# A change to a kernel

A Trainium2 kernel in raw Bass. Each change is traced through the code before it is run; then its result is given, and at the end why.

## The inputs

From the reference program:

~~~python
D_MODEL = 1024
BATCH = 1
SEQ = 256
DEPTH = 2
HEAD_DIM = 64
ATTN_WIDTH = D_MODEL // 2
N_Q_HEADS = ATTN_WIDTH // HEAD_DIM
N_KV_HEADS = 2
GQA_GROUP = N_Q_HEADS // N_KV_HEADS
KV_WIDTH = N_KV_HEADS * HEAD_DIM
WINDOW = 128
BLOCK = 128
N_BUCKETS = 32
MAX_DISTANCE = 128
SSM_GROUP_CH = 16
SSM_WIDTH = D_MODEL // 2
SSM_GROUPS = SSM_WIDTH // SSM_GROUP_CH
SSM_STATE = 64
DT_MIN = 1e-3
DT_MAX = 1e-1
N_BRANCHES = 2
IN_COLS = ATTN_WIDTH + 2 * KV_WIDTH + SSM_WIDTH + N_BRANCHES * D_MODEL
D_FF = 2816
N_EXPERTS = 8
TOP_K = 2
D_FF_EXPERT = 3584
N_DENSE = (DEPTH + 1) // 2
N_MOE = DEPTH // 2
PLE_DIM = 256
DEEPNORM_ALPHA = (2 * DEPTH) ** 0.25
DEEPNORM_BETA = (8 * DEPTH) ** -0.25
LN_EPS = 1e-5
NEG_INF = -1e30
kernel_name = "hybrid_swa_s5_moe_deepnorm"
~~~

The reference program's inputs, by name, type and shape:

~~~text
x: float32 [1, 256, 1024]
p: float32 [2, 1, 256, 256]
rel_bias: float32 [32, 8]
w_in: float32 [2, 1024, 3328]
attn_sinks: float32 [2, 8]
ssm_lambda_re: float32 [2, 32, 64]
ssm_lambda_im: float32 [2, 32, 64]
ssm_log_dt: float32 [2, 32]
ssm_b_re: float32 [2, 32, 64, 16]
ssm_b_im: float32 [2, 32, 64, 16]
ssm_c_re: float32 [2, 32, 16, 64]
ssm_c_im: float32 [2, 32, 16, 64]
ssm_d: float32 [2, 512]
w_glu: float32 [2, 512, 512]
b_glu: float32 [2, 512]
w_branch_attn: float32 [2, 512, 1024]
w_branch_ssm: float32 [2, 512, 1024]
w_out: float32 [2, 1024, 1024]
ln1_g: float32 [2, 1024]
ln1_b: float32 [2, 1024]
ffn_w_gate_up: float32 [1, 1024, 5632]
ffn_w_down: float32 [1, 2816, 1024]
moe_router: float32 [1, 1024, 8]
moe_w_gate_up: float32 [1, 8, 1024, 7168]
moe_w_down: float32 [1, 8, 3584, 1024]
ple_w_proj: float32 [2, 256, 1024]
ple_w_gate: float32 [2, 1024, 1024]
ln2_g: float32 [2, 1024]
ln2_b: float32 [2, 1024]
~~~

## The kernel

This version passes the check below. Parts that the changes do not touch are left out, as marked.

~~~python
from contextlib import ExitStack
import numpy as np
import concourse.bass as bass
from concourse import mybir
F32 = mybir.dt.float32
F32R = mybir.dt.float32r
I32 = mybir.dt.int32
U32 = mybir.dt.uint32
ALU = mybir.AluOpType
ACT = mybir.ActivationFunctionType
AX = mybir.AxisListType.X
P = 128
D = 1024
SEQ = 256
DEPTH = 2
KD = D // P
NB = SEQ // P
HEADS, HD, BUCKETS = 8, 64, 32
AW = 512
KA = AW // P
SG, SCH, SST = 32, 16, 64
ST = SG * SST // P
# ... lines 23 to 60 left out
def program(nc, x, xT_in, pT_in, relb, hot_in, const_in, sinks, lre_in, lim_in, ldt_in, b_in, c_in,
# ... lines 62 to 64 left out
    with ctx:
# ... lines 66 to 81 left out
        small = place("small", [P, 40, 32])
# ... lines 83 to 90 left out
        bias = place("bias", [P, HEADS, SEQ])
        phase = place("phase", [P, 2, 2, 4, SEQ])
        bmat = place("bmat", [P, DEPTH, 2, 4, P])
        cmat = place("cmat", [P, 2, DEPTH * ST, 32])
        ptm = place("ptm", [P, 2, 512])
# ... lines 96 to 134 left out
        def cut(n, *dims, reset=None):
            if reset is not None:
# ... lines 137 to 145 left out
        qT = cut(4 * SEQ, 4)
# ... lines 147 to 150 left out
        lg = cut(4 * SEQ, 4)
        pr = cut(8 * P, 8)
# ... lines 153 to 163 stand in the diff
        assert at[0] <= ARENA
        craw = cut(2 * DEPTH * ST * 32, 2, reset=0)
        relb_sb = cut(HEADS * P, HEADS)
        hot_sb = cut(BIAS_W)
        rows = arena[:, PROBS_AT:PROBS_AT + HEADS * BIAS_W].rearrange("p (h m) -> p h m", h=HEADS)
        def sm(i, n=32, j=0):
            return small[:, i, j:j + n]
        (LRE, LIM, LDT, DT, RR, TH, K1, K2, SN, SH, CS, NR, NI, DEN, CRE, CIM) = range(16)
        PWR, PWI = 16, 24
        sm_d, sm_hb = sm(32, 8), sm(33, 8)
# ... lines 174 to 180 stand in the diff
        selm = small[:, 39, 0:16].rearrange("p (a b) -> p a b", a=2)
        oh = small[:, 33, 8:24].rearrange("p (a b) -> p a b", a=2)
        topf = small[:, 32, 8:24].rearrange("p (a b) -> p a b", a=2)
        gts = sm(35, 6, 20)
        cnt = sm(36, 2, 12)
        psum = ctx.enter_context(nc.psum_tensor("psum", [P, 8, 512], F32))
        bank = [psum[:, i, :] for i in range(8)]
# ... lines 188 to 197 left out
        prep_in, const_dma, x_dma, bias_dma = sem("prep_landed"), sem("const_landed"), sem("x_landed"), sem("bias_moved")
        angle_dma, table_dma, xT_dma = sem("state_parameters_landed"), sem("bias_tables_landed"), sem("transposed_input_landed")
        powers_ready, bias_banks = sem("powers_ready"), (7, 6, 5, 4)
        bias_ps, bias_row, bias_out = sem("bias_row_ready"), sem("bias_row_copied"), sem("bias_row_stored")
# ... lines 202 to 204 left out
        params_ready, phase_ready, phase_used = sem("params_ready"), sem("phase_ready"), sem("phase_used")
# ... lines 206 to 208 left out
        rot_ready, rot_used, xs_ready, y_full, y_free = (sem("rotated_back"), sem("rotated_back_used"), sem("states_ready"),
                                                         sem("y_full"), sem("y_free"))
# ... lines 211 to 214 left out
        soft_in, soft_exp, probs = sem("logits_ready"), sem("exp_ready"), sem("probs_ready")
# ... lines 216 to 227 left out
        def arrived(eng, u):
            eng.wait_ge(landed[u % RING], 16 * (u // RING + 1))
# ... lines 230 to 241 left out
        def make_hi(eng, u, laps=0):
            n = split_index(u)
            eng.wait_ge(landed[u % RING], 16 * (u // RING + 1) + laps * 16)
            if n >= SPLIT:
                eng.wait_ge(halves_used, n - SPLIT + 1 + laps * RING)
            eng.activation(wh[:, u % SPLIT, :], ring[:, u % RING, :], ACT.Copy).then_inc(hi_ready, 1)
        def make_lo(eng, u, laps=0):
            eng.wait_ge(hi_ready, split_index(u) + 1 + laps * RING)
            eng.tensor_tensor(wl[:, u % SPLIT, :], ring[:, u % RING, :], wh[:, u % SPLIT, :].bitcast(F32),
                              ALU.subtract).then_inc(lo_ready, 1)
        class Chain:
            def __init__(self, eng, s):
                self.eng, self.sem, self.n, self.base = eng, s, 0, 0
            def link(self, ins):
# ... lines 256 to 261 stand in the diff
            def krows(w, k, n=2):
# ... lines 263 to 270 stand in the diff
            yield krows(w_pp[l], 0)
            yield from (krows(w_pg[l], k) for k in range(0, KD, 2))
        @block.sync
        def _(sp):
            for row, src in ((LDT, ldt_in), (LIM, lim_in), (LRE, lre_in)):
                sp.dma_start(small[:, row, :], src).then_inc(angle_dma, 16)
# ... lines 277 to 290 left out
            def small_loads():
                for dst, src in ((bmat[:].rearrange("p a b c d -> p (a b c d)"), b_in), (craw.rearrange("p a b -> p (a b)"), c_in),
                                 (sm_d, d_in), (sm_hb, bglu_in), (sink, sinks)):
                    sp.dma_start(dst, src).then_inc(prep_in, 16)
                sp.dma_start(cst[:], const_in[:, :]).then_inc(const_dma, 16)
            def skew_bias():
                sp.wait_ge(bias_row, HEADS)
# ... lines 298 to 300 left out
                sp.dma_start(bias[:], flat.rearrange("h (q m) -> q h m", m=BIAS_W - 1)[:, :, 0:SEQ]).then_inc(bias_dma, 16)
# ... lines 302 to 339 left out
            sp.wait_ge(unit_used, DEPTH * PLAIN_UNITS)
# ... lines 341 to 367 left out
        def _(pe):
# ... lines 369 to 386 left out
            def bias_rows(turn):
                if turn == 0:
                    pe.wait_ge(table_dma, 32)
                for n, b in enumerate(bias_banks):
                    h = 4 * turn + n
                    if turn:
                        pe.wait_ge(bias_row, h - 3)
# ... lines 394 to 396 left out
            for l in range(DEPTH):
                U, G = l * (DENSE_UNITS + FFN_UNITS), l * GEMM_GROUPS
                state = {"u": U, "g": G}
                if l:
                    pe.wait_ge(xT_ready, 4)
                def project(kind):
                    u, g = state["u"], state["g"]
                    w = slot(u, KD)
                    arrived(pe, u)
                    b = open_group(g)
                    for t in range(2):
                        for q, m in ((0, HD), (HD, HD)) if kind == "kv" else ((0, P),):
                            for k in range(KD):
                                mm = pe.matmul(b[q:q + m, t * SEQ:(t + 1) * SEQ], w[:, k, t * m:(t + 1) * m], xT[:, k, :],
                                               start=(k == 0), stop=(k == KD - 1))
                    mm.then_inc(g_full, 1)
                    state["g"] += 1
                    if kind == "kv":
                        b = open_group(g + 1)
                        for t in range(NB):
                            for k in range(KD):
                                mm = pe.matmul(b[:, t * P:(t + 1) * P], xT[:, k, t * P:(t + 1) * P], w[:, k, P:2 * P],
                                               start=(k == 0), stop=(k == KD - 1))
                        mm.then_inc(g_full, 1)
                        state["g"] += 1
                    pe.drain().then_inc(unit_used, 1)
                    state["u"] += 1
                def input_states(b):
                    if b == 0:
                        pe.wait_ge(u_ready, 2 * (l + 1))
                        pe.wait_ge(prep_in, 80)
                    if 8 * l + b >= 1:
                        pe.wait_ge(bu_free, 8 * l + b)
                    for t in range(2):
                        i = 2 * b + t
                        q, c = 32 * (i % 4), i // 4
                        for ri in range(2):
                            mm = pe.matmul(bank[2 + t][:, ri * SEQ:(ri + 1) * SEQ], bmat[q:q + 32, l, ri, c, :],
                                           uT[q:q + 32, c, :], start=True, stop=True)
                    mm.then_inc(bu_full, 1)
                def output_states(b):
                    c = b // 2
                    if b == 0:
                        pe.wait_ge(params_ready, 1)
                    pe.wait_ge(xs_ready, 2 * (8 * l + b + 1))
                    if b % 2 == 0 and 4 * l + c >= 1:
                        pe.wait_ge(y_free, 4 * l + c)
                    for t in range(2):
                        i = 2 * b + t
                        q = 32 * (i % 4)
                        for ri in range(2):
                            mm = pe.matmul(bank[4][q:q + 32, 0:SEQ], cmat[:, ri, l * ST + i, :],
                                           xs[:, ri, t * SEQ:(t + 1) * SEQ], start=(ri == 0), stop=(ri == 1))
                    mm.then_inc(y_full, 1)
                def scores(i):
                    n, kv = i // 2, i % 2
                    if i == 0:
                        pe.wait_ge(qk_ready, 4 * (l + 1))
                        pe.wait_ge(bias_row, HEADS)
                    if 4 * l + i >= 1:
                        pe.wait_ge(pt_ready, 4 * l + i)
                    keys = SEQ if n else P
                    for j in range(4):
                        h = 4 * kv + j
                        q = HD * (h % 2)
                        mm = pe.matmul(halves(5 + j % 2)[:, j // 2, SEQ - keys:SEQ], qT[q:q + HD, h // 2, n * P:(n + 1) * P],
                                       kT[q:q + HD, kv, 0:keys], start=True, stop=True)
                    mm.then_inc(sc_full, 1)
                def transpose_probs(i):
                    n = i // 2
                    if i == 0:
                        pe.wait_ge(const_dma, 16)
                    pe.wait_ge(probs, 4 * l + i + 1)
                    for j in range(4):
                        for s in range(1 - n, 2):
                            mm = pe.transpose(bank[5 + j // 2][:, (2 * (j % 2) + s) * P:(2 * (j % 2) + s + 1) * P],
                                              lg[:, j, s * P:(s + 1) * P], ident)
                    mm.then_inc(pt_full, 1)
                def attend(i):
                    n, kv = i // 2, i % 2
                    pe.wait_ge(pt_ready, 4 * l + i + 1)
                    if 4 * l + i >= 1:
                        pe.wait_ge(a_ready, 4 * l + i)
                    for j in range(4):
                        blocks = range(1 - n, 2)
                        for s in blocks:
                            mm = pe.matmul(bank[7][HD * (j % 2):HD * (j % 2) + HD, (j // 2) * P:(j // 2 + 1) * P],
                                           vt[:, s - 1 + n, kv * HD:(kv + 1) * HD], pr[:, 2 * j + s, :],
                                           start=(s == blocks[0]), stop=(s == 1))
                    mm.then_inc(av_full, 1)
                project("u")
                if l == 0:
                    bias_rows(0)
                project("u")
# ... lines 491 to 518 stand in the diff
                w = slot(u, KA)
                for m in range(4):
                    if m % 2 == 0:
                        b = open_group(g + m // 2)
                    for k in range(KA):
                        mm = pe.matmul(b[:, (m % 2) * SEQ:(m % 2 + 1) * SEQ], w[:, k, m * P:(m + 1) * P], ga[:, k, :],
                                       start=(k == 0), stop=(k == KA - 1))
# ... lines 526 to 532 stand in the diff
                    arrived(pe, u + i)
                for c in range(KD):
                    b = open_group(g + c)
                    for s, act in ((0, aT), (1, sT)):
# ... lines 537 to 669 left out
            def project(j, o, u, it):
                for kk in (0, 4):
                    pe.wait_ge(lo_ready, split_index(u) + 1 + it * EXPERT_UNITS)
                    for k in range(4):
                        mm = product(bank[HIDDEN_BANKS[j % 2][o]], xgh[:, kk + k, :], xgl[:, kk + k, :], u, 4, k, 0, 512,
                                     kk + k == 0, kk + k == KD - 1)
                    if o and kk:
                        mm.then_inc(h_full, 1)
                        pe.drain().then_inc(halves_used, 1)
                    else:
                        mm.then_inc(halves_used, 1)
                    u += 1
# ... lines 682 to 741 left out
            project(0, 0, order_first[("g", 0)], 0)
            project(0, 1, order_first[("u", 0)], 0)
            project(1, 0, order_first[("g", 1)], 0)
# ... lines 745 to 750 left out
        def _(act):
            act.wait_ge(exp_in, 1)
            act.activation(sm(SN), sm(TH), ACT.Sin).then_inc(exp_out, 1)
            act.activation(sm(SH), sm(TH), ACT.Sin, scale=0.5).then_inc(exp_out, 1)
            def copy_rows(turn):
                for n, b in enumerate(bias_banks):
                    h = 4 * turn + n
                    act.wait_ge(bias_ps, h + 1)
                    act.activation(rows[:, h, :], bank[b][:, 0:BIAS_W], ACT.Copy).then_inc(bias_row, 1)
            for l in range(DEPTH):
                G = l * GEMM_GROUPS
                gate = [0]
                def group(g):
# ... lines 764 to 776 stand in the diff
                        act.wait_ge(av_full, 4 * l + i)
                    n = i // 2
                    for j in range(2):
                        src = bank[5 + j][:, :].rearrange("p (h s n) -> p h s n", h=2, s=2)
                        dst = pr[:, 4 * j:4 * j + 4, :].rearrange("p (h s) n -> p h s n", h=2)
                        ins = act.activation(dst[:, :, 1 - n:, :], src[:, :, 1 - n:, :], ACT.Copy)
                    ins.then_inc(pt_ready, 1)
                def copy_attended(i):
                    n, kv = i // 2, i % 2
                    act.wait_ge(av_full, 4 * l + i + 1)
                    src = bank[7][:, 0:2 * P].rearrange("p (c n) -> p c n", c=2)
                    act.activation(aT[:, 2 * kv:2 * kv + 2, n * P:(n + 1) * P], src, ACT.Copy).then_inc(a_ready, 1)
# ... lines 789 to 794 left out
                for g in (2, 3):
                    src = group(g)
                    act.activation(qT[:, 2 * (g - 2):2 * (g - 1), :], src, ACT.Copy, scale=HD ** -0.5).then_inc(qk_ready, 1)
# ... lines 798 to 801 left out
                act.nop().then_inc(g_free[0], 1)
                act.wait_ge(g_full, G + 6)
# ... lines 804 to 816 stand in the diff
                    ins.then_inc(glu_th, 1)
# ... lines 818 to 823 stand in the diff
                        act.wait_ge(g_full, g + 1)
                        b, q = i // 2, i % 2
                        src = bank[g % 2][:, :].rearrange("p (k n) -> p k n", k=4)
                        act.activation(dst[:, 4 * q:4 * q + 4, b * P:(b + 1) * P], src, ACT.Copy).then_inc(done, 1)
                        if done is xT_ready:
                            act.wait_ge(done, n0 + i + 1)
                            act.nop().then_inc(g_free[g % 2], 1)
                U = l * (DENSE_UNITS + FFN_UNITS) + PLAIN_UNITS
# ... lines 832 to 840 left out
                if l == 1:
                    act.wait_ge(soft_in, 2 * 4 * DEPTH + 1)
                    act.activation(gts[:, 0:2], gts[:, 0:2], ACT.Exp).then_inc(soft_exp, 1)
# ... lines 844 to 849 left out
                for o, b in enumerate(OUT_BANKS):
                    ins = act.activation(pth[:, o, :], bank[b][:, :], ACT.Tanh, scale=0.5)
                ins.then_inc(pg_th, 1)
# ... lines 853 to 946 left out
        def _(pool):
# ... lines 948 to 951 left out
                    pool.wait_ge(ln_used, 2 * n)
                pool.dma_start(lnp[:], ln_in[n]).then_inc(ln_dma, 16)
# ... lines 954 to 1000 stand in the diff
                    pool.dma_start(pT[:], pT_in[1].rearrange("(k p) n -> p k n", p=P)).then_inc(pt_dma, 16)
                else:
# ... lines 1003 to 1007 left out
        def _(dve):
            c = Chain(dve, dve_step)
            link = c.link
            def exp_accurate(dst, src, t1, t2, t3):
                link(dve.tensor_scalar(t1, src, -87.0, 88.0, ALU.max, ALU.min))
                link(dve.tensor_scalar(t2, t1, 1.4426950408889634, 12582912.0, ALU.mult, ALU.add))
                link(dve.tensor_scalar(t2, t2, -12582912.0, None, ALU.add))
                link(dve.scalar_tensor_tensor(out=t1, in0=t2, scalar=-0.693359375, in1=t1, op0=ALU.mult, op1=ALU.add))
                link(dve.scalar_tensor_tensor(out=t1, in0=t2, scalar=2.12194440e-4, in1=t1, op0=ALU.mult, op1=ALU.add))
                link(dve.tensor_scalar(t3, t1, 1 / 5040.0, 1 / 720.0, ALU.mult, ALU.add))
                for co in (1 / 120.0, 1 / 24.0, 1 / 6.0, 0.5, 1.0, 1.0):
                    link(dve.tensor_tensor(t3, t3, t1, ALU.mult))
                    link(dve.tensor_scalar(t3, t3, co, None, ALU.add))
                link(dve.tensor_scalar(t2, t2, 127.0, 8388608.0, ALU.add, ALU.mult))
                link(dve.tensor_copy(t1.bitcast(I32), t2))
                link(dve.tensor_tensor(dst, t3, t1, ALU.mult))
            dve.wait_ge(angle_dma, 48)
            exp_accurate(sm(DT), sm(LDT), sm(NR), sm(NI), sm(DEN))
            link(dve.tensor_tensor(sm(TH), sm(LIM), sm(DT), ALU.mult))
            link(dve.tensor_scalar(sm(K1), sm(TH), 0.15915494309189535, 12582912.0, ALU.mult, ALU.add))
            link(dve.tensor_scalar(sm(K1), sm(K1), -12582912.0, None, ALU.add))
            for part in (6.28125, 1.9340515136718750e-3, 1.2556659146e-06):
                link(dve.scalar_tensor_tensor(out=sm(TH), in0=sm(K1), scalar=-part, in1=sm(TH), op0=ALU.mult, op1=ALU.add))
            dve.tensor_scalar(sm(TH), sm(TH), -3.1415925, 3.1415925, ALU.max, ALU.min).then_inc(exp_in, 1)
            dve.wait_ge(exp_out, 2)
            link(dve.tensor_tensor(sm(CS), sm(SH), sm(SH), ALU.mult))
            link(dve.tensor_scalar(sm(CS), sm(CS), -2.0, 1.0, ALU.mult, ALU.add))
            dve.tensor_copy(sm(PWR), sm(CS))
            link(dve.tensor_copy(sm(PWI), sm(SN)))
            for j in range(7):
                a, b = sm(PWR + j), sm(PWI + j)
                dve.tensor_tensor(sm(K1), a, a, ALU.mult)
                dve.tensor_tensor(sm(K2), b, b, ALU.mult)
                link(dve.tensor_tensor(sm(PWI + j + 1), a, b, ALU.mult))
# ... lines 1042 to 1077 stand in the diff
                        link(dve.bn_stats(stat[:, h, :], src[:, b, h * 512:(h + 1) * 512]))
                    link(dve.bn_aggr(mv, stat))
                    dve.tensor_scalar(veps, mv[:, 1:2], EPS, None, ALU.add).then_inc(var_ready, 1)
                    dve.wait_ge(rstd_ready, NB * n + b + 1)
                    link(dve.tensor_scalar(dst[:, b, :], src[:, b, :], mv[:, 0:1], rstd, ALU.subtract, ALU.mult))
# ... lines 1083 to 1088 left out
            def route():
# ... lines 1090 to 1095 left out
                dve.tensor_tensor(gts[:, 0:2], top[:, :, 1], top[:, :, 0], ALU.subtract).then_inc(soft_in, 1)
                dve.wait_ge(soft_exp, 8 * DEPTH + 1)
                link(dve.tensor_scalar(gts[:, 2:4], gts[:, 0:2], 1.0, None, ALU.add))
                link(dve.reciprocal(gts[:, 2:4], gts[:, 2:4]))
# ... lines 1100 to 1109 left out
            def assign_slots():
# ... lines 1111 to 1115 left out
                link(dve.tensor_reduce(cnt[:, 0:1], bank[2][:, 16:24], AX, ALU.max))
                link(dve.tensor_scalar(cnt[:, 0:1], cnt[:, 0:1], float(P), float(NE), ALU.is_gt, ALU.mult))
                link(dve.tensor_scalar(cnt[:, 0:1], cnt[:, 0:1], float(NE - 1), None, ALU.add))
                dve.nop().then_inc(routed, 1)
                dve.tensor_copy(npass[0:1, 0:1], cnt[0:1, 0:1]).then_inc(pass_ready, 1)
                dve.wait_ge(pass_ready, 1)
# ... lines 1122 to 1132 stand in the diff
                    dve.wait_ge(bu_full, n + 1)
                    re, im = psum[:, 2:4, 0:SEQ], psum[:, 2:4, SEQ:2 * SEQ]
                    p4 = prod.rearrange("p a (t n) -> p a t n", t=2)
                    c4, s4 = phase[:, pn % 2, 0, t0:t0 + 2, :], phase[:, pn % 2, 1, t0:t0 + 2, :]
                    dve.tensor_tensor(p4[:, 0], re, c4, ALU.mult)
                    dve.tensor_tensor(p4[:, 1], im, s4, ALU.mult)
                    dve.tensor_tensor(p4[:, 2], im, c4, ALU.mult)
                    dve.tensor_tensor(p4[:, 3], re, s4, ALU.mult).then_inc(bu_free, 1)
                    dve.wait_ge(bu_free, n + 1)
                    dve.tensor_tensor(vw[:, 0, :], prod[:, 0, :], prod[:, 1, :], ALU.add)
                    link(dve.tensor_tensor(vw[:, 1, :], prod[:, 2, :], prod[:, 3, :], ALU.subtract))
                    for t in range(2):
                        i = l * ST + 2 * b + t
                        for ri in range(2):
# ... lines 1147 to 1152 stand in the diff
                    dve.tensor_tensor(rot[:, 1, :], vw[:, 3, :], si, ALU.mult)
                    dve.tensor_tensor(rot[:, 2, :], vw[:, 2, :], si, ALU.mult)
# ... lines 1155 to 1160 stand in the diff
                    dve.wait_ge(sc_full, 4 * l + i + 1)
                    if l == 0 and i == 0:
                        dve.wait_ge(bias_dma, 16)
                    if 4 * l + i >= 1:
                        dve.wait_ge(pt_full, 4 * l + i)
                    for j in range(2):
                        h = 4 * kv + j
                        ins = dve.tensor_tensor(lg[:, j:4:2, o:], halves(5 + j)[:, :, o:], bias[:, h:h + 3:2, o:], ALU.add)
                    link(ins)
                    link(dve.tensor_reduce(mx, lg[:, :, o:], AX, ALU.max))
# ... lines 1171 to 1182 stand in the diff
                                      ALU.mult).then_inc(probs, 1)
                def skip_term(ch):
                    dve.wait_ge(y_full, 8 * l + 2 * ch + 2)
# ... lines 1186 to 1195 stand in the diff
                dve.wait_ge(gelu_th, l + 1)
                link(dve.scalar_tensor_tensor(out=ga, in0=ga, scalar=1.0, in1=yT, op0=ALU.add, op1=ALU.mult))
# ... lines 1198 to 1203 stand in the diff
                    g = 16 + k
                    dve.wait_ge(g_full, G + g + 1)
# ... lines 1206 to 1217 left out
                for o, b in enumerate(OUT_BANKS):
                    part = xa[:, o // 2, (o % 2) * 512:(o % 2 + 1) * 512]
                    link(dve.scalar_tensor_tensor(out=part, in0=bank[b][:, :], scalar=0.5, in1=part, op0=ALU.mult, op1=ALU.add))
                U = l * (DENSE_UNITS + FFN_UNITS) + PLAIN_UNITS
                dve.wait_ge(pT_hi, l + 1)
                dve.tensor_tensor(pTl[:], pT[:], pTh[:].bitcast(F32), ALU.subtract).then_inc(pT_lo, 1)
                make_lo(dve, U)
                layer_norm(2 * l, xa, xb)
                if l == 1:
                    dve.wait_ge(rt_hi, 1)
                    dve.tensor_tensor(rtl[:], rt, rth[:].bitcast(F32), ALU.subtract).then_inc(rt_lo, 1)
                for i in range(4):
# ... lines 1230 to 1232 left out
                    part = (slice(None), slice(4 * q, 4 * q + 4), slice(b * P, (b + 1) * P))
                    dve.tensor_tensor(xTl[part], bank[g % 2][:, :].rearrange("p (k n) -> p k n", k=4), xTh[part].bitcast(F32),
                                      ALU.subtract).then_inc(xT_lo, 1)
# ... lines 1236 to 1247 left out
                for o, b in enumerate((0, 1, 4, 7)):
                    part = xa[:, o // 2, (o % 2) * 512:(o % 2 + 1) * 512]
                    link(dve.scalar_tensor_tensor(out=ptmp[:], in0=pth[:, o, :], scalar=1.0, in1=bank[b][:, :], op0=ALU.add, op1=ALU.mult))
                    link(dve.scalar_tensor_tensor(out=part, in0=ptmp[:], scalar=0.5, in1=part, op0=ALU.mult, op1=ALU.add))
                if l == 1:
# ... lines 1253 to 1255 left out
                    for b in range(NB):
                        dve.tensor_scalar(pick[:, b, :], iota, posm[:, b, 0:1], None, ALU.is_equal)
                        ins = dve.tensor_scalar(pickw[:, b, :], iota, posm[:, b, 0:1], comb[:, b, 0:1], ALU.is_equal, ALU.mult)
                    ins.then_inc(pick_ready, 1)
# ... lines 1260 to 1266 left out
                def hidden_lo(i, par):
                    dve.wait_ge(hid_hi, i)
                    dve.tensor_tensor(hidl[:, par, :], hff[:], hidh[:, par, :].bitcast(F32), ALU.subtract).then_inc(h_ready, 1)
                    dve.wait_ge(h_ready, i)
                if l == 0:
# ... lines 1272 to 1289 left out
                    for o, b in enumerate(OUT_BANKS):
                        part = xa[:, o // 2, (o % 2) * 512:(o % 2 + 1) * 512]
# ... lines 1292 to 1296 left out
            def picks(n):
                for b in range(NB):
                    slot = posm[:, b, bass.ds(n, 1)]
                    dve.tensor_scalar(pick[:, b, :], iota, slot, None, ALU.is_equal)
                    ins = dve.tensor_scalar(pickw[:, b, :], iota, slot, comb[:, b, bass.ds(n, 1)], ALU.is_equal, ALU.mult)
                ins.then_inc(pick_ready, 1)
            def gathered_lo(x0, n, it):
                for half in range(2):
                    dve.wait_ge(xg_ready, n + half + 1)
                    x = x0 + half
                    dve.tensor_tensor(xgl[:, 4 * half:4 * half + 4, :], bank[5 + x % 2][:, :].rearrange("p (a b) -> p a b", a=4),
                                      xgh[:, 4 * half:4 * half + 4, :].bitcast(F32), ALU.subtract).then_inc(xg_lo, 1)
# ... lines 1309 to 1316 left out
            def hidden_lo(i, x, it):
                dve.wait_ge(hT_ready, it * ESTEPS + i + 1)
                dve.tensor_tensor(hidl[:, i % 2, :], bank[5 + x % 2][:, :], hidh[:, i % 2, :].bitcast(F32),
                                  ALU.subtract).then_inc(hT_lo, 1)
                dve.wait_ge(hT_lo, it * ESTEPS + i + 1)
                dve.nop().then_inc(x_free[x % 2], 1)
            def expert(it, last):
# ... lines 1324 to 1346 left out
                for o in range(2):
                    g = x + 1 + o
                    dve.wait_ge(x_full, it * SLOT_GROUPS + g + 1 + EARLY)
                    part = xa[:, 0, o * 512:(o + 1) * 512]
                    link(dve.tensor_tensor(part, bank[5 + g % 2][:, :], part, ALU.add))
                    dve.nop().then_inc(x_free[g % 2], 1)
                for o in range(2):
                    dve.wait_ge(spread_full, 2 * it + o + 1)
                    part = xa[:, 1, o * 512:(o + 1) * 512]
                    dve.tensor_tensor(part, bank[2 + o][:, :], part, ALU.add).then_inc(outer_added, 1)
# ... lines 1357 to 1420 left out
~~~

## The check

Each version is built for the chip and then run in the instruction-level simulator with its race detector on. The run must end, and the outputs must be finite and agree with the reference within bounds. A version can fail by a data race, a semaphore race, a deadlock, NaN or inf, wrong values, a read of memory that it has not written, or a refusal by the build. The simulator fills memory that was never written with NaN and refuses most reads of bytes that still belong to an earlier tile.

## Change 1, to the kernel above

~~~diff
--- before.py
+++ after.py
@@ -153,11 +153,10 @@
         aT = cut(4 * SEQ, 4)
         assert at[0] - PROBS_AT >= HEADS * BIAS_W
         yT = cut(4 * SEQ, 4)
-        ga = qT
-        sT = lg
         prod = cut(4 * 2 * SEQ, 4)
         vw = cut(4 * 2 * SEQ, 4)
         rot = cut(4 * 2 * SEQ, 4)
+        ga, sT = (prod[:, 2 * i:2 * i + 2, :].rearrange("p a (t n) -> p (a t) n", t=2) for i in range(2))
         xs = cut(2 * 2 * SEQ, 2)
         mT = rot.rearrange("p a b -> p (a b)").rearrange("p (a b) -> p a b", a=KD)
         mtmp = prod.rearrange("p a b -> p (a b)")[:, 0:2 * SEQ].rearrange("p (a b) -> p a b", a=2)
@@ -174,7 +173,7 @@
         sink = sm(34, 16)
         stat = small[:, 35, 0:12].rearrange("p (a b) -> p a b", a=2)
         mv, veps, rstd, half_neg = sm(35, 2, 12), sm(35, 1, 14), sm(35, 1, 15), sm(35, 1, 16)
-        mx, esk, den = sm(36, 4), sm(36, 4, 4), sm(36, 4, 8)
+        mx, esk, den, neg_mx = sm(36, 4), sm(36, 4, 4), sm(36, 4, 8), sm(36, 4, 16)
         sm_t = small[:, 37, 0:32]
         lgt = small[:, 38, 0:16].rearrange("p (a b) -> p a b", a=2)
         top = small[:, 38, 16:32].rearrange("p (a b) -> p a b", a=2)
@@ -256,6 +255,32 @@
                 ins.then_inc(self.sem, 1)
                 self.n += 1
                 self.eng.wait_ge(self.sem, self.base + self.n)
+        def phases(eng, link, tmp, l, ch):
+            n = 4 * l + ch
+            co, si = phase[:, n % 2, 0], phase[:, n % 2, 1]
+            eng.memset(co[:, :, 0:1], 1.0)
+            link(eng.memset(si[:, :, 0:1], 0.0))
+            for j in range(8):
+                k = 1 << j
+                s0 = l * ST + 4 * ch
+                wr = small[:, PWR + j, s0:s0 + 4].unsqueeze(2).to_broadcast([P, 4, k])
+                wi = small[:, PWI + j, s0:s0 + 4].unsqueeze(2).to_broadcast([P, 4, k])
+                t1, t2 = (tmp[:, i, 0:4 * k].rearrange("p (a b) -> p a b", a=4) for i in range(2))
+                eng.tensor_tensor(co[:, :, k:2 * k], co[:, :, 0:k], wr, ALU.mult)
+                eng.tensor_tensor(t1, si[:, :, 0:k], wi, ALU.mult)
+                eng.tensor_tensor(si[:, :, k:2 * k], si[:, :, 0:k], wr, ALU.mult)
+                link(eng.tensor_tensor(t2, co[:, :, 0:k], wi, ALU.mult))
+                eng.tensor_tensor(co[:, :, k:2 * k], co[:, :, k:2 * k], t1, ALU.subtract)
+                link(eng.tensor_tensor(si[:, :, k:2 * k], si[:, :, k:2 * k], t2, ALU.add))
+        def states(eng, l, b):
+            n = 8 * l + b
+            eng.wait_ge(rot_ready, n + 1)
+            if n:
+                eng.wait_ge(y_full, n)
+            eng.tensor_tensor(xs[:, 0, :], rot[:, 0, :], rot[:, 1, :], ALU.subtract).then_inc(xs_ready, 1)
+            eng.tensor_tensor(xs[:, 1, :], rot[:, 2, :], rot[:, 3, :], ALU.add).then_inc(xs_ready, 1)
+        def vector_states(l, b):
+            return l == 0 and 2 <= b <= 5
         def dense_units(l):
             def cols(w, c, n=256):
                 return w.rearrange("(k p) n -> p k n", p=P)[:, :, c:c + n]
@@ -263,8 +288,9 @@
                 return w.rearrange("(k p) n -> p k n", p=P)[:, k:k + n, :]
             wi = w_in[l]
             yield from (cols(wi, c) for c in (768, 1024, 0, 256, 512))
-            yield from (cols(wi, c) for c in range(1280, 3328, 256))
+            yield from (cols(wi, c) for c in range(1280, 3072, 256))
             yield cols(w_glu[l], 0, 512)
+            yield cols(wi, 3072)
             yield from (cols(w_ba[l], c, 512) for c in (0, 512))
             yield from (cols(w_bs[l], c, 512) for c in (0, 512))
             yield from (krows(w_out[l], k) for k in range(0, KD, 2))
@@ -491,28 +517,26 @@
                 if l == 0:
                     bias_rows(1)
                 input_states(0)
-                project("q"), project("q"), project("kv")
+                project("q")
                 input_states(1)
-                scores(0)
+                project("q")
+                input_states(2), output_states(0)
+                project("kv")
+                input_states(3), output_states(1), scores(0)
                 project("g")
-                output_states(0), input_states(2)
+                input_states(4), output_states(2)
                 project("g")
-                transpose_probs(0), output_states(1), input_states(3)
+                transpose_probs(0), input_states(5), output_states(3)
                 project("g")
-                attend(0), scores(1)
+                attend(0), scores(1), input_states(6), output_states(4)
                 project("g")
-                output_states(2), input_states(4)
+                transpose_probs(1), input_states(7), output_states(5)
                 project("g")
-                transpose_probs(1), output_states(3), input_states(5)
+                attend(1), scores(2), output_states(6)
                 project("g")
-                attend(1), scores(2)
+                transpose_probs(2), output_states(7)
                 project("g")
-                output_states(4), input_states(6)
-                project("g")
-                transpose_probs(2), output_states(5), input_states(7)
                 attend(2), scores(3)
-                output_states(6), output_states(7)
-                transpose_probs(3), attend(3)
                 u, g = state["u"], state["g"]
                 arrived(pe, u)
                 pe.wait_ge(gelu_ready, l + 1)
@@ -526,7 +550,11 @@
                     if m % 2:
                         mm.then_inc(g_full, 1)
                 pe.drain().then_inc(unit_used, 1)
-                u, g = u + 1, g + 2
+                state["u"], state["g"] = u + 1, g + 2
+                transpose_probs(3)
+                project("g")
+                attend(3)
+                u, g = state["u"], state["g"]
                 pe.wait_ge(a_ready, 4 * (l + 1))
                 pe.wait_ge(s_ready, l + 1)
                 for i in range(4):
@@ -764,13 +792,16 @@
                     act.wait_ge(g_full, G + g + 1)
                     return halves(g % 2)
                 def gates():
-                    g = 6 + gate[0]
+                    g = 6 + gate[0] if gate[0] < 7 else 15
                     act.activation(gth[:, 2 * gate[0]:2 * gate[0] + 2, :], group(g), ACT.Tanh, scale=0.5).then_inc(g_free[g % 2], 1)
                     gate[0] += 1
                 def exp_probs(i):
                     act.wait_ge(soft_in, 2 * (4 * l + i + 1))
                     act.activation(esk, esk, ACT.Exp).then_inc(soft_exp, 1)
-                    act.activation(lg[:, :, (1 - i // 2) * P:], lg[:, :, (1 - i // 2) * P:], ACT.Exp).then_inc(soft_exp, 1)
+                    for j in range(4):
+                        part = lg[:, j, (1 - i // 2) * P:]
+                        ins = act.activation(part, part, ACT.Exp, bias=neg_mx[:, j:j + 1], accum_out=den[:, j:j + 1])
+                    ins.then_inc(soft_exp, 1)
                 def copy_probs(i):
                     act.wait_ge(pt_full, 4 * l + i + 1)
                     if 4 * l + i >= 1:
@@ -804,13 +835,16 @@
                 act.activation(vt, bank[1][:, 0:2 * P].rearrange("p (a b) -> p a b", a=2), ACT.Copy).then_inc(qk_ready, 1)
                 act.wait_ge(qk_ready, 4 * l + 4)
                 act.nop().then_inc(g_free[1], 1)
-                gates(), exp_probs(0), gates(), copy_probs(0), gates(), copy_attended(0), gates(), exp_probs(1), gates()
-                copy_probs(1), gates(), copy_attended(1), gates(), exp_probs(2), gates(), copy_probs(2), copy_attended(2)
-                exp_probs(3), copy_probs(3), copy_attended(3)
+                gates()
+                exp_probs(0), gates(), copy_probs(0), gates(), copy_attended(0)
+                exp_probs(1), gates(), copy_probs(1), gates(), copy_attended(1)
+                exp_probs(2), gates(), copy_probs(2)
                 act.wait_ge(gelu_in, l + 1)
                 act.activation(ga, ga, ACT.Tanh, scale=GELU_C).then_inc(gelu_th, 1)
+                gates(), copy_attended(2)
+                exp_probs(3)
                 for m in range(4):
-                    g = 14 + m // 2
+                    g = 13 + m // 2
                     act.wait_ge(g_full, G + g + 1)
                     ins = act.activation(uT[:, m, :], bank[g % 2][:, (m % 2) * SEQ:(m % 2 + 1) * SEQ], ACT.Tanh,
                                          bias=sm_hb[:, 4 * l + m:4 * l + m + 1], scale=0.5)
@@ -818,6 +852,7 @@
                     if m % 2:
                         act.wait_ge(glu_th, 4 * l + m + 1)
                         act.nop().then_inc(g_free[g % 2], 1)
+                copy_probs(3), gates(), copy_attended(3)
                 def turned(g0, dst, done, n0, next_reader=None):
                     for i in range(4):
                         g = G + g0 + i
@@ -954,47 +989,27 @@
             pool.dma_start(pT[:], pT_in[0].rearrange("(k p) n -> p k n", p=P)).then_inc(pt_dma, 16)
             load_ln(0)
             pool.wait_ge(powers_ready, 1)
-            def phases(l, ch):
+            def make_phases(l, ch):
                 n = 4 * l + ch
                 if n >= 2:
                     pool.wait_ge(phase_used, 2 * (n - 1))
-                co, si = phase[:, n % 2, 0], phase[:, n % 2, 1]
-                pool.memset(co[:, :, 0:1], 1.0)
-                c.link(pool.memset(si[:, :, 0:1], 0.0))
-                for j in range(8):
-                    k = 1 << j
-                    s0 = l * ST + 4 * ch
-                    wr = small[:, PWR + j, s0:s0 + 4].unsqueeze(2).to_broadcast([P, 4, k])
-                    wi = small[:, PWI + j, s0:s0 + 4].unsqueeze(2).to_broadcast([P, 4, k])
-                    t1, t2 = ptm[:, 0, 0:4 * k].rearrange("p (a b) -> p a b", a=4), ptm[:, 1, 0:4 * k].rearrange("p (a b) -> p a b", a=4)
-                    pool.tensor_tensor(co[:, :, k:2 * k], co[:, :, 0:k], wr, ALU.mult)
-                    pool.tensor_tensor(t1, si[:, :, 0:k], wi, ALU.mult)
-                    pool.tensor_tensor(si[:, :, k:2 * k], si[:, :, 0:k], wr, ALU.mult)
-                    c.link(pool.tensor_tensor(t2, co[:, :, 0:k], wi, ALU.mult))
-                    pool.tensor_tensor(co[:, :, k:2 * k], co[:, :, k:2 * k], t1, ALU.subtract)
-                    c.link(pool.tensor_tensor(si[:, :, k:2 * k], si[:, :, k:2 * k], t2, ALU.add))
+                phases(pool, c.link, ptm, l, ch)
                 pool.nop().then_inc(phase_ready, 1)
-            def states(l, b):
-                n = 8 * l + b
-                pool.wait_ge(rot_ready, n + 1)
-                if n:
-                    pool.wait_ge(y_full, n)
-                pool.tensor_tensor(xs[:, 0, :], rot[:, 0, :], rot[:, 1, :], ALU.subtract).then_inc(xs_ready, 1)
-                pool.tensor_tensor(xs[:, 1, :], rot[:, 2, :], rot[:, 3, :], ALU.add).then_inc(xs_ready, 1)
             def root(n):
                 for b in range(NB):
                     pool.wait_ge(var_ready, NB * n + b + 1)
                     pool.tensor_tensor(rstd, veps, half_neg, ALU.pow).then_inc(rstd_ready, 1)
-            phases(0, 0), phases(0, 1)
+            make_phases(0, 1)
             for l in range(DEPTH):
                 for b in range(8):
-                    states(l, b)
+                    if not vector_states(l, b):
+                        states(pool, l, b)
                     if b % 2 and b // 2 + 2 < 4:
-                        phases(l, b // 2 + 2)
+                        make_phases(l, b // 2 + 2)
                 root(2 * l)
                 load_ln(2 * l + 1)
                 if l == 0:
-                    phases(1, 0), phases(1, 1)
+                    make_phases(1, 0), make_phases(1, 1)
                     root(1)
                     load_ln(2)
                     pool.wait_ge(pT_lo, 1)
@@ -1042,36 +1057,38 @@
                 dve.tensor_tensor(sm(PWR + j + 1), sm(K1), sm(K2), ALU.subtract)
                 link(dve.tensor_scalar(sm(PWI + j + 1), sm(PWI + j + 1), 2.0, None, ALU.mult))
             dve.nop().then_inc(powers_ready, 1)
+            phases(dve, link, vw, 0, 0)
             link(dve.tensor_tensor(sm(K1), sm(LRE), sm(DT), ALU.mult))
             exp_accurate(sm(RR), sm(K1), sm(NR), sm(NI), sm(DEN))
-            link(dve.tensor_tensor(sm(NR), sm(RR), sm(CS), ALU.mult))
-            link(dve.tensor_scalar(sm(NR), sm(NR), -1.0, None, ALU.add))
-            link(dve.tensor_tensor(sm(NI), sm(RR), sm(SN), ALU.mult))
-            link(dve.tensor_tensor(sm(DEN), sm(LRE), sm(LRE), ALU.mult))
-            link(dve.tensor_tensor(sm(K1), sm(LIM), sm(LIM), ALU.mult))
-            link(dve.tensor_tensor(sm(DEN), sm(DEN), sm(K1), ALU.add))
-            link(dve.reciprocal(sm(DEN), sm(DEN)))
-            link(dve.tensor_tensor(sm(CRE), sm(NR), sm(LRE), ALU.mult))
-            link(dve.tensor_tensor(sm(K1), sm(NI), sm(LIM), ALU.mult))
-            link(dve.tensor_tensor(sm(CRE), sm(CRE), sm(K1), ALU.add))
-            link(dve.tensor_tensor(sm(CRE), sm(CRE), sm(DEN), ALU.mult))
-            link(dve.tensor_tensor(sm(CIM), sm(NI), sm(LRE), ALU.mult))
-            link(dve.tensor_tensor(sm(K1), sm(NR), sm(LIM), ALU.mult))
-            link(dve.tensor_tensor(sm(CIM), sm(CIM), sm(K1), ALU.subtract))
-            link(dve.tensor_tensor(sm(CIM), sm(CIM), sm(DEN), ALU.mult))
-            dve.wait_ge(prep_in, 80)
-            wide = [P, DEPTH * ST, 32]
-            cr, ci = (craw[:, r, :].rearrange("p (a b) -> p a b", b=32) for r in range(2))
-            kr, ki = (sm(r).unsqueeze(2).to_broadcast(wide) for r in (CRE, CIM))
-            sc = prod.rearrange("p a b -> p (a b)")[:, 0:DEPTH * ST * 32].rearrange("p (a b) -> p a b", b=32)
-            link(dve.tensor_tensor(cmat[:, 0], cr, kr, ALU.mult))
-            link(dve.tensor_tensor(sc, ci, ki, ALU.mult))
-            link(dve.tensor_tensor(cmat[:, 0], cmat[:, 0], sc, ALU.subtract))
-            link(dve.tensor_tensor(cmat[:, 1], cr, ki, ALU.mult))
-            link(dve.tensor_tensor(sc, ci, kr, ALU.mult))
-            link(dve.tensor_tensor(cmat[:, 1], cmat[:, 1], sc, ALU.add))
-            link(dve.tensor_scalar(cmat[:, 1], cmat[:, 1], -1.0, None, ALU.mult))
-            dve.tensor_scalar(sm_hb, sm_hb, 0.5, None, ALU.mult).then_inc(params_ready, 1)
+            def output_parameters():
+                link(dve.tensor_tensor(sm(NR), sm(RR), sm(CS), ALU.mult))
+                link(dve.tensor_scalar(sm(NR), sm(NR), -1.0, None, ALU.add))
+                link(dve.tensor_tensor(sm(NI), sm(RR), sm(SN), ALU.mult))
+                link(dve.tensor_tensor(sm(DEN), sm(LRE), sm(LRE), ALU.mult))
+                link(dve.tensor_tensor(sm(K1), sm(LIM), sm(LIM), ALU.mult))
+                link(dve.tensor_tensor(sm(DEN), sm(DEN), sm(K1), ALU.add))
+                link(dve.reciprocal(sm(DEN), sm(DEN)))
+                link(dve.tensor_tensor(sm(CRE), sm(NR), sm(LRE), ALU.mult))
+                link(dve.tensor_tensor(sm(K1), sm(NI), sm(LIM), ALU.mult))
+                link(dve.tensor_tensor(sm(CRE), sm(CRE), sm(K1), ALU.add))
+                link(dve.tensor_tensor(sm(CRE), sm(CRE), sm(DEN), ALU.mult))
+                link(dve.tensor_tensor(sm(CIM), sm(NI), sm(LRE), ALU.mult))
+                link(dve.tensor_tensor(sm(K1), sm(NR), sm(LIM), ALU.mult))
+                link(dve.tensor_tensor(sm(CIM), sm(CIM), sm(K1), ALU.subtract))
+                link(dve.tensor_tensor(sm(CIM), sm(CIM), sm(DEN), ALU.mult))
+                dve.wait_ge(prep_in, 80)
+                wide = [P, DEPTH * ST, 32]
+                cr, ci = (craw[:, r, :].rearrange("p (a b) -> p a b", b=32) for r in range(2))
+                kr, ki = (sm(r).unsqueeze(2).to_broadcast(wide) for r in (CRE, CIM))
+                sc = prod.rearrange("p a b -> p (a b)")[:, 0:DEPTH * ST * 32].rearrange("p (a b) -> p a b", b=32)
+                link(dve.tensor_tensor(cmat[:, 0], cr, kr, ALU.mult))
+                link(dve.tensor_tensor(sc, ci, ki, ALU.mult))
+                link(dve.tensor_tensor(cmat[:, 0], cmat[:, 0], sc, ALU.subtract))
+                link(dve.tensor_tensor(cmat[:, 1], cr, ki, ALU.mult))
+                link(dve.tensor_tensor(sc, ci, kr, ALU.mult))
+                link(dve.tensor_tensor(cmat[:, 1], cmat[:, 1], sc, ALU.add))
+                link(dve.tensor_scalar(cmat[:, 1], cmat[:, 1], -1.0, None, ALU.mult))
+                dve.tensor_scalar(sm_hb, sm_hb, 0.5, None, ALU.mult).then_inc(params_ready, 1)
             def layer_norm(n, src, dst):
                 for b in range(NB):
                     for h in range(2):
@@ -1122,11 +1139,11 @@
             for l in range(DEPTH):
                 G = l * GEMM_GROUPS
                 dve.wait_ge(u_ready, 2 * (l + 1))
-                def scan_states(b):
+                def scan_states(b, between=None):
                     ch, n = b // 2, 8 * l + b
                     pn = 4 * l + ch
-                    if b % 2 == 0:
-                        dve.wait_ge(phase_ready, pn + 1)
+                    if b % 2 == 0 and pn:
+                        dve.wait_ge(phase_ready, pn)
                     t0 = 2 * (b % 2)
                     co = phase[:, pn % 2, 0, t0:t0 + 2, :].rearrange("p a b -> p (a b)")
                     si = phase[:, pn % 2, 1, t0:t0 + 2, :].rearrange("p a b -> p (a b)")
@@ -1147,6 +1164,8 @@
                             ins = dve.tensor_tensor_scan(vw[:, 2 + ri, t * SEQ:(t + 1) * SEQ], small[:, RR, i:i + 1].to_broadcast([P, SEQ]),
                                                          vw[:, ri, t * SEQ:(t + 1) * SEQ], 0.0, ALU.mult, ALU.add)
                     link(ins)
+                    if between is not None:
+                        normalise(between)
                     if n:
                         dve.wait_ge(xs_ready, 2 * n)
                     dve.tensor_tensor(rot[:, 0, :], vw[:, 2, :], co, ALU.mult)
@@ -1155,6 +1174,8 @@
                     dve.tensor_tensor(rot[:, 3, :], vw[:, 3, :], co, ALU.mult).then_inc(rot_ready, 1)
                     dve.wait_ge(rot_ready, n + 1)
                     dve.nop().then_inc(phase_used, 1)
+                    if vector_states(l, b):
+                        states(dve, l, b)
                 def logits(i):
                     n, kv = i // 2, i % 2
                     o = (1 - n) * P
@@ -1171,12 +1192,10 @@
                     sk = sink[:, 8 * l + 4 * kv:8 * l + 4 * kv + 4]
                     link(dve.tensor_tensor(mx, mx, sk, ALU.max))
                     dve.tensor_tensor(esk, sk, mx, ALU.subtract).then_inc(soft_in, 1)
-                    dve.tensor_tensor(lg[:, :, o:], lg[:, :, o:], mx.unsqueeze(2).to_broadcast([P, 4, SEQ - o]),
-                                      ALU.subtract).then_inc(soft_in, 1)
+                    dve.tensor_scalar(neg_mx, mx, -1.0, None, ALU.mult).then_inc(soft_in, 1)
                 def normalise(i):
                     o = (1 - i // 2) * P
                     dve.wait_ge(soft_exp, 2 * (4 * l + i + 1))
-                    link(dve.tensor_reduce(den, lg[:, :, o:], AX, ALU.add))
                     link(dve.tensor_tensor(den, den, esk, ALU.add))
                     link(dve.reciprocal(den, den))
                     dve.tensor_tensor(lg[:, :, o:], lg[:, :, o:], den.unsqueeze(2).to_broadcast([P, 4, SEQ - o]),
@@ -1186,10 +1205,12 @@
                     link(dve.scalar_tensor_tensor(out=yT[:, ch, :], in0=uT[:, ch, :], scalar=sm_d[:, 4 * l + ch:4 * l + ch + 1],
                                                   in1=bank[4][:, 0:SEQ], op0=ALU.mult, op1=ALU.add))
                     dve.nop().then_inc(y_free, 1)
-                scan_states(0), scan_states(1), logits(0), scan_states(2), normalise(0), scan_states(3)
-                logits(1), skip_term(0), scan_states(4), normalise(1), scan_states(5), skip_term(1)
-                logits(2), scan_states(6), normalise(2), scan_states(7), skip_term(2)
-                logits(3), normalise(3), skip_term(3)
+                scan_states(0)
+                if l == 0:
+                    output_parameters()
+                scan_states(1), scan_states(2), skip_term(0), scan_states(3), logits(0)
+                scan_states(4, between=0), skip_term(1), scan_states(5), logits(1)
+                scan_states(6, between=1), skip_term(2), scan_states(7), logits(2), normalise(2), skip_term(3)
                 link(dve.tensor_tensor(ga, yT, yT, ALU.mult))
                 link(dve.tensor_scalar(ga, ga, 0.044715, 1.0, ALU.mult, ALU.add))
                 dve.tensor_tensor(ga, ga, yT, ALU.mult).then_inc(gelu_in, 1)
@@ -1198,6 +1219,7 @@
                 dve.tensor_scalar(ga, ga, 0.5, None, ALU.mult).then_inc(gelu_ready, 1)
                 dve.wait_ge(gelu_ready, l + 1)
                 link(dve.tensor_scalar(yT, ga, 0.5, None, ALU.mult))
+                logits(3), normalise(3)
                 dve.wait_ge(glu_th, 4 * (l + 1))
                 dve.scalar_tensor_tensor(out=sT, in0=uT, scalar=1.0, in1=yT, op0=ALU.add, op1=ALU.mult).then_inc(s_ready, 1)
                 for k in range(KD):
~~~

### Trace

1. The hunks, in order.
- `ga` and `sT` move from `qT`/`lg` to halves of `prod`. `neg_mx` takes row 36, columns 16 to 19.
- `phases` and `states` become shared helpers. `vector_states` selects l=0, b=2..5.
- `dense_units` puts `w_glu` before the last gate unit.
- The PE schedule is reordered: `output_states(0)` moves ahead of `scores(0)`, and the last gate project follows the GLU.
- ACT: `exp_probs` uses bias and `accum_out`; gate 7 reads group 15 and the GLU reads 13 and 14.
- Pool makes phases from n=1 and skips four states.
- DVE makes phase 0, defers `output_parameters`, runs four states, and moves the normalisations and `logits(3)`.

2. Aliases. `prod` is [128, 4, 512], so `ga` is rows 0 and 1 as [4, 256] and `sT` is rows 2 and 3. `prod` is last read by the scans before `ga` is written on the same engine, with links between. `mtmp` covers only row 0. It belongs to the mixing stage, and PE's `ga` reads in groups 13 and 14 precede `g_full` for group 16. `sT` does not overlap `mtmp`. Closed for the printed lines.

3. `neg_mx`. In row 36, `mx` is 0–3, `esk` 4–7, `den` 8–11, `cnt` 12–13 and `neg_mx` 16–19, so nothing printed overlaps. Its write carries the second `soft_in` increment, and ACT waits `2 * (4 * l + i + 1)` before reading it. Each `accum_out` is one [128,1] column, summed along the free dimension, which the Trainium skill's "ScalarE activation tables" states. The queue is FIFO, so the fourth activation's increment follows the other three. Counts stay 2 per i, so the later `2 * 4 * DEPTH + 1` still fits.

4. Units and groups. Columns 1280 to 2816 make seven gate units, then `w_glu`, then 3072. PE runs gates as groups 6..12, GLU as 13 and 14, last gate as 15. ACT's `6 + gate[0] if gate[0] < 7 else 15` agrees, and so does `g = 13 + m // 2`. Bank parity: 13 uses bank 1, 14 bank 0, 15 bank 1, 16 bank 0; 13 to 15 are freed in that order by ACT. The last `gates()` precedes `copy_attended(3)`, whose `a_ready` PE awaits before group 16, so DVE's later gate reads are covered.

5. Can two engines incrementing `xs_ready` let a wait pass early? At b=2, DVE waits `xs_ready` >= 4 before rotating, so Pool's increments for 0 and 1 have landed. DVE then raises it to 6. At b=5 it reaches 12. At b=6, DVE waits 12 before `rot_ready` 7, which Pool needs. The increments are ordered; closed.

6. Phases. `make_phases(0, 1)` gives `phase_ready` 1, and scan b=2 (pn=1) waits 1. For pn=3 it waits 3, and for l=1 pn=4 it waits 4, which is n=4's increment. Phase 0 is built on DVE with `vw` as scratch: 4·128 = 512 fits a row, and links end it before scan 0. Pool's n=2 waits `phase_used` 2.

7. Deadlock trial. DVE `states(2)` needs `y_full` 2, from `output_states(1)`; the preceding `input_states(3)` needs `bu_free` 3, which scan 2 gave before its states. `states(3)` needs `y_full` 3; `output_states(2)` needs `y_free` 1, from `skip_term(0)` before scan 3. `states(4)` needs `output_states(3)`, behind `transpose_probs(0)`, whose `probs` 1 comes from `between=0`. `states(5)` needs `output_states(4)`, behind `attend(0)`; ACT reaches `copy_probs(0)` after group 7. At the tail, `logits(3)` needs `scores(3)` and `pt_full` 3, both before the GLU; ACT does `exp_probs(3)` before the GLU tanh. No cycle appears.

8. Deferred parameters. `craw` lies at arena 0..2047. Its last read now follows scan 0, so `bu_free` 1 no longer covers it, but PE waits `params_ready` in `output_states(0)` before kv and all gates, so gate writes are ordered after it. The first arena cuts and ACT's u copies are left out, so overlap with earlier writers stays undecided. The scratch `sc` is 1024 elements of `prod`, free after scan 0's link.

9. PSUM bank 4 after the reorder. `bias_banks` is `(7, 6, 5, 4)`. In `bias_rows(1)`, h=7 writes bank 4, and ACT's `copy_rows(1)` reads `bank[b][:, 0:BIAS_W]` with the increment taking `bias_row` to 8. `output_states` writes `bank[4][q:q + 32, 0:SEQ]`, the same bank and quadrants. Before the change, PE ran `scores(0)` first, with `pe.wait_ge(bias_row, HEADS)`, so bank 4 was covered too. Now `output_states(0)` is issued before kv and before `scores(0)`.

10. Does another wait cover ACT's read of h=7? `bias_rows(1)` itself waits at most `bias_row` 7−3 = 4. `input_states(0)` waits `u_ready` 2 and `prep_in`; `input_states(1)` and `(2)` wait `bu_free` 1 and 2, from DVE. DVE there waits `u_ready`, `bu_full`, `xs_ready` and `prep_in`; its `bias_dma` wait sits in `logits(0)`, after scan 3. Pool waits on rotations. `output_states(0)` waits `params_ready` and `xs_ready` 2. `open_group(2)` and `(3)` concern ACT's frees of groups 0 and 1; group 2's free is needed only by `open_group(4)`, after bank 4 is written. Nothing printed carries `bias_row` 8 to PE. The exact place of `copy_rows(1)` on ACT is left out. It would be covered only if it came before the second `u_ready` or the free of group 1, although its input follows both u projects.

11. The pair is an ACT read and a TensorE write on one bank and quadrant. The Trainium skill's page "PSUM — Partial Sum Buffer" says such a pair must be guarded by semaphore per bank × quadrant and otherwise collides. The DVE parameter chain probably makes the gap long in time, but time is not order.

12. Weighing: counts, group parity, aliases and the wait graph close. The open fault is the bank 4 reuse at layer 0, met early, before any output. The forecast is a data race there, with the omitted ACT lines the main doubt.

Verdict before the run: it fails with a data race (chance of passing: 36 in 100).

### Result

The version failed with a data race.

~~~text
PsumBankConflict: PSUM bank conflict (core 0): PE WRITE(psum) and the earlier Activation READ(psum) both use PSUM bank 4, partitions 0-31, and nothing orders them: the earlier instruction is Activation instruction #12 and engine PE is only synchronized with Activation instructions through #8.
Prior Instruction I-4679 : ACT Activation wait:S[bias_row_ready]>=8 out=[dt.float32@arena_67_set+9600:[[18952, 128], [1, 384]]] in=[dt.float32@psum_set+2048:[[4096, 128], [1, 384]], 0, 1, 0] func=ActivationFunctionType.Copy  update:S[bias_row_copied]++1
Current Instruction I-971 :  PE Matmult wait:S[states_ready]>=2 out=[dt.float32@psum_set+2048:[[4096, 32], [1, 256]]] in=[dt.float32@arena_67_set+17152:[[18952, 128], [1, 256]], dt.float32@cmat_65_set:[[2048, 128], [1, 32]]] start_tensor_calc=True stop_tensor_calc=False tile_size=(128, 32) tile_position=(0, 0) 
~~~

## Trying a fix

Steps 9 and 10 found this. Prior I-4679, Activation #12, reads psum+2048, bank 4, for h=7; current I-971 is the first matmul of `output_states(0)`, with `states_ready` >= 2, while PE knows Activation only through #8. PE must wait for `bias_row` 8 before that write.

~~~diff
--- before.py
+++ after.py
@@ -465,4 +465,5 @@
                     if b == 0:
                         pe.wait_ge(params_ready, 1)
+                        pe.wait_ge(bias_row, HEADS)
                     pe.wait_ge(xs_ready, 2 * (8 * l + b + 1))
                     if b % 2 == 0 and 4 * l + c >= 1:
~~~

The eighth `bias_row` increment belongs to the read of bank 4 itself, so the wait orders all bias copies before `output_states(0)`. PE has already issued `bias_rows(1)`, and Activation #12 likely stands before the q copies, so no cycle should arise. At layer 1 the wait is already met. The reordered tail and the shared `xs_ready` counts close on recount. The remaining risk is a second fault in left-out lines, above all the later reads of `craw` in the arena. Chance of passing: 77 in 100.

The patched version passed the check.

The run confirms that the new wait orders the reported pair and that no later check trips; the patched version was not run on a chip. The patch cures the fault, and the reordered schedule stays. It gives up only the freedom of `output_states(0)` to run before the bias copies have ended. The forecast guessed from left-out lines where Activation #12 stands. The wait in `scores` remains and now repeats the earlier one.

## Why change 1 failed

The deciding rule is in the Trainium skill's page on PSUM: two engines on one bank × quadrant need a semaphore between them. Before change 1, PE ran `scores(0)` ahead of `output_states(0)`, so `pe.wait_ge(bias_row, HEADS)` in `scores` also stood in front of the bank 4 write. By that page, an actual overlap on a chip raises `PSUM_COLLISION` and mostly gives a colliding reader wrong data.

The trace in hindsight. The forecast was right, and by the real cause. Steps 9 to 11 decide the case, and they hold.

Step 10 left open the omitted place of `copy_rows(1)` on ACT, which step 12 called the main doubt. The message settles it: no wait of PE up to the bank 4 write covers that copy.

Step 8 left undecided whether `craw` overlaps earlier arena writers. The patched version keeps the deferred `output_parameters` and raised no race, so no such race shows in the simulator. The same pass agrees with the closings of steps 2 to 7, although it tests none of those hunks alone.

To carry over. When a reorder moves a PSUM write ahead of a block holding a wait, list the banks that wait was guarding. Then look for another wait that orders the last access by another engine to each bank before the moved write.
